# A change to a kernel

A Trainium2 kernel in Tile. Each change is traced through the code before it is run; then its result is given, and at the end why.

## The inputs

From the reference program:

~~~python
D_MODEL = 1024
BATCH = 1
SEQ = 1024
DEPTH = 1
N_META = 16
D_MIX = D_MODEL
D_ATTN = D_MIX // 2
D_CONV = D_MIX - D_ATTN
ATTN_HEADS = 4
HEAD_DIM = D_ATTN // (2 * ATTN_HEADS)
V_HEAD_DIM = 2 * HEAD_DIM
ROPE_DIM = HEAD_DIM // 4
ROPE_THETA = 500000.0
CONV_WIDTH = 31
D_FF = 4 * D_MODEL
Q_BLOCK = 128
EPS = 1e-6
N_Q_COLS = ATTN_HEADS * 2 * HEAD_DIM
N_K_COLS = ATTN_HEADS * 2 * HEAD_DIM
N_V_COLS = ATTN_HEADS * V_HEAD_DIM
N_C_COLS = 2 * D_CONV
D_IN = N_Q_COLS + N_K_COLS + N_V_COLS + N_C_COLS
kernel_name = "hymba_diffattn_conformer_hybrid"
_drawn_inputs = setup_inputs
def setup_inputs(seed: int = 0) -> dict:
    key = jax.random.key(seed)
    ks = jax.random.split(key, 20)
    f = jnp.float32
    n = lambda k, shape, s: (jax.random.normal(k, shape, f) * s).astype(f)
    return {
        "x": n(ks[0], (BATCH, SEQ, D_MODEL), 1.0),
        "meta_tokens": n(ks[1], (N_META, D_MODEL), 1.0),
        "norm1_gain": 1.0 + n(ks[2], (DEPTH, D_MODEL), 0.02),
        "w_in": n(ks[3], (DEPTH, D_MODEL, D_IN), D_MODEL ** -0.5),
        "q_norm_gain": 1.0 + n(ks[4], (DEPTH, HEAD_DIM), 0.02),
        "k_norm_gain": 1.0 + n(ks[5], (DEPTH, HEAD_DIM), 0.02),
        "lambda_q1": n(ks[6], (DEPTH, HEAD_DIM), 0.1),
        "lambda_k1": n(ks[7], (DEPTH, HEAD_DIM), 0.1),
        "lambda_q2": n(ks[8], (DEPTH, HEAD_DIM), 0.1),
        "lambda_k2": n(ks[9], (DEPTH, HEAD_DIM), 0.1),
        "subln_gain": 1.0 + n(ks[10], (DEPTH, V_HEAD_DIM), 0.02),
        "conv_w": n(ks[11], (DEPTH, CONV_WIDTH, D_CONV), CONV_WIDTH ** -0.5),
        "conv_b": n(ks[12], (DEPTH, D_CONV), 0.02),
        "conv_ln_gain": 1.0 + n(ks[13], (DEPTH, D_CONV), 0.02),
        "conv_ln_bias": n(ks[14], (DEPTH, D_CONV), 0.02),
        "w_out": n(ks[15], (DEPTH, D_MIX, D_MODEL), D_MIX ** -0.5),
        "norm2_gain": 1.0 + n(ks[16], (DEPTH, D_MODEL), 0.02),
        "w_up": n(ks[17], (DEPTH, D_MODEL, D_FF), D_MODEL ** -0.5),
        "w_down": n(ks[18], (DEPTH, D_FF, D_MODEL), D_FF ** -0.5),
    }
def setup_inputs(seed=0):
    import zlib
    import numpy as np
    out = dict(_drawn_inputs(seed))
    spreads = {}
    factors = {'norm1_gain': 2.851,
     'q_norm_gain': 6.126,
     'k_norm_gain': 5.251,
     'lambda_q1': 4.294,
     'lambda_k2': 8.0,
     'subln_gain': 5.054,
     'conv_b': 4.123,
     'conv_ln_gain': 6.486,
     'conv_ln_bias': 7.658,
     'norm2_gain': 3.51}
    for name, (base, spread) in spreads.items():
        noise = np.random.default_rng([zlib.crc32(name.encode()), seed]).standard_normal(out[name].shape)
        drawn = base * np.exp(spread * noise) if base else spread * noise
        out[name] = __import__('jax').numpy.asarray(drawn.astype(out[name].dtype))
    for name, factor in factors.items():
        out[name] = (out[name] * factor).astype(out[name].dtype)
    return out
~~~

## The kernel

This version passes the check below. Parts that the changes do not touch are left out, as marked.

~~~python
import math
from contextlib import ExitStack
import concourse.bass as bass
import concourse.tile as tile
from concourse import mybir
from concourse.masks import make_identity
from concourse._compat import with_exitstack
F32 = mybir.dt.float32
F32R = mybir.dt.float32r
BF16 = mybir.dt.bfloat16
AF = mybir.ActivationFunctionType
ALU = mybir.AluOpType
AX = mybir.AxisListType
P = 128
D = 1024
NT = 8
NMETA = 16
NPOS = NMETA + NT * P
NH = 4
HD = 64
TAPS = 31
NF = 4096
EPS = 1e-6
NSLOT = 7
MASKED = -1e30
LATER = -200000
LOOK = 2
UQB = 3
FIN = 2
VPOS = 4
SPOS = 6
APOS = 1
CACT = [-4] * 4 + [-1, -1, 0, 0]
VBANK = "xsxsxxxxx"
C0 = 2
CS = 1.0
W0 = 17
AOUT = (21, 21, 22, 23, 24, 25, 26, 27, 28, 29, 31, 32)
KLAG = 1
BLAG = 1
PRI = -150
@with_exitstack
def hybrid_layer_kernel(
# ... lines 44 to 46 left out
    meta: bass.AP,
    w_in: bass.AP,
    q_gain: bass.AP,
    k_gain: bass.AP,
# ... lines 51 to 59 left out
):
    nc = tc.nc
    V, S, T, G = nc.vector, nc.scalar, nc.tensor, nc.gpsimd
    cp = ctx.enter_context(tc.tile_pool(name="cp", bufs=1))
    sp = ctx.enter_context(tc.tile_pool(name="sp", bufs=3))
    big = ctx.enter_context(tc.tile_pool(name="big", bufs=NSLOT))
    dr = ctx.enter_context(tc.tile_pool(name="dr", bufs=1, space=bass.MemoryType.DRAM))
    trp = ctx.enter_context(tc.tile_pool(name="trp", bufs=2, space=bass.MemoryType.PSUM))
    ps_a = tc.tile_pool(name="ps_a", bufs=6, space=bass.MemoryType.PSUM, reuse_waits="tile")
    pa = ps_a.__enter__()
    def slot(shape, dt, name):
        return big.tile(shape, dt, tag="slot", name=name)
    def tmp(shape, dt, name):
        return sp.tile(shape, dt, tag="tmp", name=name, bufs=4)
    def small(shape, name, bufs=2):
        return sp.tile(shape, F32, tag=name, name=name, bufs=bufs)
    def tr_bank(name):
        return trp.tile([P, 4, P], F32, tag="tr", name=name)
    RS = V
    warm = cp.tile([P, 1], F32, tag="warm", name="warm")
    G.memset(warm, 0.0)
    S.activation(warm, warm, AF.Exp)
    ident = cp.tile([P, P], F32, tag="ident", name="ident")
    make_identity(nc, ident)
    identb = cp.tile([P, P], BF16, tag="identb", name="identb")
    V.tensor_copy(identb, ident)
    maskb = cp.tile([P, P], BF16, tag="maskb", name="maskb")
    G.memset(maskb, 0.0)
    G.affine_select(out=maskb, in_=maskb, compare_op=ALU.is_ge, fill=MASKED, base=0,
                    pattern=[[-1, P]], channel_multiplier=1)
    mhalf = cp.tile([P, 8], F32, tag="mhalf", name="mhalf")
    G.memset(mhalf, -0.5)
    def rsqrt_of(dst, ss, eps):
        parts, n = ss.shape
        ms = small([P, 8], "ms", 4)[:parts, :n]
        RS.tensor_scalar(ms, ss, eps, None, ALU.add)
        G.tensor_tensor(out=dst, in0=ms, in1=mhalf[:parts, :n], op=ALU.pow)
    def split(hi, lo, src):
        S.activation(hi, src, AF.Copy)
        V.tensor_tensor(out=lo, in0=src, in1=hi.bitcast(F32), op=ALU.subtract)
    def load_row(w, src, k, gain=None):
        raw = sp.tile([P, 512], F32, tag="raw", name="raw", bufs=4)
        nc.sync.dma_start(raw, src[k * P:(k + 1) * P, :])
        if gain is None:
            split(w[:, 0, k, :], w[:, 1, k, :], raw)
        else:
            g = gain[:, k:k + 1]
            S.activation(w[:, 0, k, :], raw, AF.Identity, scale=g)
            V.scalar_tensor_tensor(w[:, 1, k, :], raw, g, w[:, 0, k, :].bitcast(F32), ALU.mult, ALU.subtract)
    def load_half(src, name, gain=None, pool=None):
        w = (pool or wpool[0]).tile([P, 2, 4, 512], F32R, tag="slot", name=name)
        for k in range(4):
            load_row(w, src, k, gain)
        return w
    def load_in(g):
        return [load_half(w_in[512 * hf:512 * hf + 512, 512 * g:512 * g + 512], f"w{g}{hf}", gains[:, 0, 4 * hf:4 * hf + 4])
                for hf in range(2)]
    wpool = [None]
    wp_a = tc.tile_pool(name="wp_a", bufs=3, reuse_waits="tile")
    wpool[0] = wp_a.__enter__()
    cv_pool = tc.tile_pool(name="cv_pool", bufs=1, side="right", reuse_waits="tile")
    cvp = cv_pool.__enter__()
    xm = cp.tile([P, 2, 8, NMETA], F32R, tag="xm", name="xm")
    mraw = slot([NMETA, D], F32, "mraw")
    nc.sync.dma_start(mraw, meta)
    xs = [slot([P, 4, D], F32, f"xs{g}") for g in range(2)]
    for t in range(2):
        nc.sync.dma_start(xs[0][:, t, :], x[t * P:(t + 1) * P, :])
    gains = cp.tile([P, 2, 8], F32, tag="gains", name="gains")
    nc.sync.dma_start(gains, ngains)
# ... lines 130 to 132 left out
    def xcol(t):
        return 4 + P * (t % 2)
    def norm_tile(src, parts, dst):
        ss = small([P, 1], "ss")
        junk = sp.tile([P, D], BF16, tag="tmp", name="junk", bufs=4)
# ... lines 138 to 141 left out
        for hf in range(2):
# ... lines 143 to 146 left out
            dst(hf, bank)
    def meta_dst(hf, bank):
        split(xm[:, 0, 4 * hf:4 * hf + 4, :], xm[:, 1, 4 * hf:4 * hf + 4, :], bank[:, :, :NMETA])
    norm_tile(mraw, NMETA, meta_dst)
# ... lines 151 to 154 left out
    def x_tile(t):
        def tok_dst(hf, bank):
            c0 = xcol(t)
            split(xT[t // 2][:, 0, 4 * hf:4 * hf + 4, c0:c0 + P],
                  xT[t // 2][:, 1, 4 * hf:4 * hf + 4, c0:c0 + P], bank)
        norm_tile(xs[t // 4][:, t % 4, :], P, tok_dst)
    x_tile(0)
    x_tile(1)
    wu = [load_in(3)]
# ... lines 164 to 167 left out
    cvec = cp.tile([P, 4, 4], F32, tag="cvec", name="cvec")
    nc.sync.dma_start(cvec, cols)
    cw = cvp.tile([P, 4, TAPS], F32, tag="cw", name="cw")
    nc.sync.dma_start(cw, taps)
    V.tensor_scalar(cw, cw, 0.5, None, ALU.mult)
    lnh = cp.tile([P, 2, 4], F32, tag="lnh", name="lnh")
    V.tensor_scalar(lnh[:, 0, :], cvec[:, :, 1], 0.5, None, ALU.mult)
    V.tensor_scalar(lnh[:, 1, :], cvec[:, :, 2], 0.5, None, ALU.mult)
    gsub = cp.tile([P, 1], F32, tag="gsub", name="gsub")
    V.tensor_scalar(gsub, cvec[:, 0, 3:4], (1.0 - 0.2) * P ** 0.5, None, ALU.mult)
    gq = tmp([P, HD], F32, "gq")
    gk = tmp([P, HD], F32, "gk")
    nc.sync.dma_start(gq, q_gain.partition_broadcast(P))
    nc.sync.dma_start(gk, k_gain.partition_broadcast(P))
    rtab = tmp([P, 9, 2, 8], F32, "rtab")
    nc.sync.dma_start(rtab, rope)
    qtab = cp.tile([P, 9, 2, 16], F32, tag="qtab", name="qtab")
    ktab = cp.tile([P, 9, 2, 16], F32, tag="ktab", name="ktab")
    for tab, g in ((qtab, gq), (ktab, gk)):
        for half in range(2):
            gh = g[:, 8 * half:8 * half + 8].unsqueeze(1).broadcast_to([P, 9, 8])
            V.tensor_tensor(out=tab[:, :, 0, 8 * half:8 * half + 8], in0=rtab[:, :, 0, :], in1=gh, op=ALU.mult)
            V.tensor_tensor(out=tab[:, :, 1, 8 * half:8 * half + 8], in0=rtab[:, :, 1, :], in1=gh, op=ALU.mult)
        V.tensor_scalar(tab[:, :, 1, 8:16], tab[:, :, 1, 8:16], -1.0, None, ALU.mult)
    V.tensor_scalar(qtab, qtab, HD ** 0.5, None, ALU.mult)
    gqk = cp.tile([P, HD], F32, tag="gqk", name="gqk")
    V.memset(gqk, 1.0)
    V.tensor_tensor(out=gqk[:, 16:], in0=gq[:, 16:], in1=gk[:, 16:], op=ALU.mult)
    V.tensor_scalar(gqk[:, 16:], gqk[:, 16:], HD ** 0.5, None, ALU.mult)
    lraw = tmp([P, 4, HD], F32, "lraw")
    nc.sync.dma_start(lraw, lams.partition_broadcast(P))
    lpr = tmp([P, 2, HD], F32, "lpr")
    V.tensor_tensor(out=lpr, in0=lraw[:, 0:2, :], in1=lraw[:, 2:4, :], op=ALU.mult)
    lsum = cp.tile([P, 2], F32, tag="lsum", name="lsum")
    V.tensor_reduce(lsum, lpr, axis=AX.X, op=ALU.add)
    lexp = cp.tile([P, 2], F32, tag="lexp", name="lexp")
    S.activation(lexp, lsum, AF.Exp)
    nlam = cp.tile([P, 1], F32, tag="nlam", name="nlam")
    V.tensor_tensor(out=nlam, in0=lexp[:, 1:2], in1=lexp[:, 0:1], op=ALU.subtract)
    V.tensor_scalar(nlam, nlam, -(0.8 - 0.6 * math.exp(-0.3 * 0)), None, ALU.add)
    NK = NPOS // 2
    KO = NMETA // 2
    csum = cvp.tile([P, 4, 15], F32, tag="csum", name="csum")
    V.tensor_tensor(out=csum, in0=cw[:, :, 30:1:-2], in1=cw[:, :, 29::-2], op=ALU.add)
    cb2 = cvp.tile([P, 4], F32, tag="cb2", name="cb2")
    V.tensor_scalar(cb2, cvec[:, :, 0], 2.0, None, ALU.mult)
    yt = cvp.tile([P, 4, NPOS], F32, tag="yt", name="yt")
    def fir(dst, src, k0, tap, n, bias):
        if bias is None:
            S.activation(dst, src[:, k0:NK], AF.Copy, scale=tap(0))
        else:
            S.activation(dst, src[:, k0:NK], AF.Identity, bias=bias, scale=tap(0))
        for d in range(1, n):
            lo = max(k0, d)
            o = dst[:, lo - k0:]
            V.scalar_tensor_tensor(o, src[:, lo - d:NK - d], tap(d), o, ALU.mult, ALU.add)
    def conv(j):
        hb = yt[:, j, :].rearrange("p (s k) -> p s k", s=2)
        with tc.high_priority(offset=LATER):
            def even(d):
                return cw[:, j, TAPS - 1 - 2 * d:TAPS - 2 * d]
            def odd(d):
                return cw[:, j, TAPS - 2 - 2 * d:TAPS - 1 - 2 * d]
            def both(d):
                return csum[:, j, d:d + 1] if d < 15 else even(d)
            xs_ = cvp.tile([P, NK], F32, tag="cx", name="cx")
            V.tensor_tensor(out=xs_, in0=hb[:, 0, :], in1=hb[:, 1, :], op=ALU.add)
            ca = cvp.tile([P, NK - KO], F32, tag="ca", name="ca")
            cb = cvp.tile([P, NK - KO + 1], F32, tag="cb", name="cb")
            cc = cvp.tile([P, NK - KO], F32, tag="cc", name="cc")
            fir(ca, hb[:, 0, :], KO, even, 16, cvec[:, j, 0:1])
            fir(cb, hb[:, 1, :], KO - 1, odd, 15, None)
            fir(cc, xs_, KO, both, 16, cb2[:, j:j + 1])
            y = yt[:, j, 0:D].rearrange("p (k s) -> p k s", s=2)
            V.tensor_tensor(out=y[:, :, 0], in0=ca, in1=cb[:, 0:NK - KO], op=ALU.add)
            V.tensor_tensor(out=cc, in0=cc, in1=ca, op=ALU.subtract)
            V.tensor_tensor(out=y[:, :, 1], in0=cc, in1=cb[:, 1:], op=ALU.subtract)
    def three(ps, st, mv, first, last):
        T.matmul(ps, st[0], mv[0], start=first, stop=False)
        T.matmul(ps, st[0], mv[1], start=False, stop=False)
        T.matmul(ps, st[1], mv[0], start=False, stop=last)
    for jp in range(2):
        if jp == 1:
            wu.append(load_in(4))
        w = wu[jp]
        order = [(0, 0), (0, 1)] if jp == 0 else []
        order += [(c, jj) for jj in range(2) for c in range(4) if (c, jj) not in order]
        for c, jj in order:
            pu = []
            for ag in range(2):
                ps = pa.tile([P, 512], F32, tag="mm", name="pu")[:, :260]
                f0 = 256 * jj + P * ag
                for k in range(8):
                    wk = w[k // 4]
                    three(ps, (wk[:, 0, k % 4, f0:f0 + P], wk[:, 1, k % 4, f0:f0 + P]),
                          (xT[c][:, 0, k, :], xT[c][:, 1, k, :]), k == 0, k == 7)
                pu.append(ps)
            th = tmp([P, 260], F32, "th")
            S.activation(th, pu[1], AF.Tanh, scale=0.5)
            for n0, n1, k0 in ((4, 260, KO + P * c), (0, 4, 2 * c)):
                dst = yt[:, 2 * jp + jj, :].rearrange("p (s k) -> p k s", s=2)[:, k0:k0 + (n1 - n0) // 2, :]
                V.scalar_tensor_tensor(dst, th[:, n0:n1].rearrange("p (k s) -> p k s", s=2), 1.0,
                                       pu[0][:, n0:n1].rearrange("p (k s) -> p k s", s=2), ALU.add, ALU.mult)
            if c == 3:
                conv(2 * jp + jj)
    def proj(w, t, bank=None):
        n = NMETA if t is None else P
        ps = (pa.tile([P, 512], F32, tag="mm", name="pq") if bank is None else bank)[:n, :]
        for k in range(8):
            if t is None:
                st = (xm[:, 0, k, :], xm[:, 1, k, :])
            else:
                c0 = xcol(t)
                st = (xT[t // 2][:, 0, k, c0:c0 + P], xT[t // 2][:, 1, k, c0:c0 + P])
            wk = w[k // 4]
            three(ps, st, (wk[:, 0, k % 4, :], wk[:, 1, k % 4, :]), k == 0, k == 7)
        return ps
    def sumsq(ps, n):
        ss = small([P, 8], "ss8")
        for g in range(8):
            junk = sp.tile([P, HD], BF16, tag="junk", name="junk3", bufs=2)
            S.activation(junk[:n], ps[:, g * HD:(g + 1) * HD], AF.Square, accum_out=ss[:n, g:g + 1])
        return ss
    def rope_inplace(v, tab, tt, n):
        m1 = tmp([P, 2, 8, 16], F32, "rot")
        for ab in range(2):
            V.tensor_tensor(out=m1[:n, ab], in0=v[:, :, 0:16],
                            in1=tab[:n, tt, ab, :].unsqueeze(1).broadcast_to([n, 8, 16]), op=ALU.mult)
        V.tensor_tensor(out=v[:, :, 0:8], in0=m1[:n, 0, :, 0:8], in1=m1[:n, 1, :, 8:16], op=ALU.add)
        V.tensor_tensor(out=v[:, :, 8:16], in0=m1[:n, 0, :, 8:16], in1=m1[:n, 1, :, 0:8], op=ALU.add)
    wk_ = load_in(1)
    kst = [slot([P, 4, NPOS], F32R, f"kst{hp}") for hp in range(2)]
    kpend = []
    kn_pool = tc.tile_pool(name="kn_pool", bufs=2, side="right", reuse_waits="tile")
    knp = kn_pool.__enter__()
    def k_front(tt):
        n = NMETA if tt == 0 else P
        ps = proj(wk_, None if tt == 0 else tt - 1)
        ss = sumsq(ps, n)
        rk = small([P, 8], "rk")
        rsqrt_of(rk[:n], ss[:n], HD * EPS)
        kn = knp.tile([P, 512], F32, tag="kn", name="kn", bufs=KLAG + 1)[:n]
        kv = kn.rearrange("p (g d) -> p g d", d=HD)
        V.tensor_tensor(out=kv, in0=ps.rearrange("p (g d) -> p g d", d=HD),
                        in1=rk[:n].unsqueeze(2).broadcast_to([n, 8, HD]), op=ALU.mult)
        rope_inplace(kv, ktab, tt, n)
        return tt, kn
    def k_back(tt, kn):
        n = NMETA if tt == 0 else P
        c0 = 0 if tt == 0 else NMETA + P * (tt - 1)
        for hp in range(2):
            kt = knp.tile([P, 2, 4, HD], F32R, tag="kt", name="kt", bufs=2)[:n]
            src = kn.rearrange("p (a h c d) -> p a h c d", a=2, h=2, c=2)[:, hp]
            split(kt[:, :, 0::3, :], kt[:, :, 1:3, :], src)
            bank = tr_bank("ktr")
            ktf = kt.bitcast(F32).rearrange("p h b d -> p (h b d)")
            for q in range(4):
                T.transpose(bank[:, q, :n], ktf[:, q * P:(q + 1) * P], ident[:n, :n])
            S.activation(kst[hp][:, :, c0:c0 + n], bank[:, :, :n], AF.Copy)
# ... lines 327 to 334 left out
    r8 = cp.tile([P, NT, 8], F32, tag="r8", name="r8")
    for t in range(NT):
        ps = proj(wq_, t)
        ss = sumsq(ps, P)
        rsqrt_of(r8[:, t, :], ss, HD * EPS)
        qv = qs[:, t, :].rearrange("p (g d) -> p g d", d=HD)
        V.tensor_tensor(out=qv, in0=ps.rearrange("p (g d) -> p g d", d=HD),
                        in1=gqk.unsqueeze(1).broadcast_to([P, 8, HD]), op=ALU.mult)
        V.tensor_tensor(out=qv[:, :, 0:1], in0=qv[:, :, 0:1], in1=qv[:, :, 0:1], op=ALU.max)
        rope_inplace(qv, qtab, t + 1, P)
    wv_ = load_in(2)
    vs, mc = [], []
    ps_a.__exit__(None, None, None)
    ps_b = tc.tile_pool(name="ps_b", bufs=2, space=bass.MemoryType.PSUM, reuse_waits="tile")
    pb = ps_b.__enter__()
    st_pool = tc.tile_pool(name="st_pool", bufs=1, side="right", reuse_waits="tile")
    stp = st_pool.__enter__()
    def xbank(name):
        return pb.tile([P, 4, P], F32, tag="x", name=name, bufs=2).rearrange("p a b -> p (a b)")
    def vbank(t):
        if VBANK[t] == "x":
            return xbank("pv")
        return pb.tile([P, 1024], F32, tag="s", name="pv")[:, :512]
    def conv_norm(t):
        cs = slice(t * P, (t + 1) * P)
        bank = tr_bank("ctr")
        for j in range(4):
            T.transpose(bank[:, j, :], yt[:, j, cs], ident)
        flat = bank.rearrange("p a b -> p (a b)")
        st6 = small([P, 6], "st6")
        V.bn_stats(st6, flat)
        mv = small([P, 2], "mv")
        V.bn_aggr(mv, st6)
        rs = small([P, 1], "rs")
        rsqrt_of(rs, mv[:, 1:2], EPS)
        V.tensor_scalar(yt[:, :, cs], bank, mv[:, 0:1], rs[:, 0:1], ALU.subtract, ALU.mult)
    def conv_act(hf, j):
        if j == 0:
            mc.append(slot([P, 2, 4, 512], F32R, f"mc{hf}"))
        bank = tr_bank("ctr2")
        for q in range(4):
            t = 4 * hf + q
            T.transpose(bank[:, q, :], yt[:, j, t * P:(t + 1) * P], ident)
        flat = bank.rearrange("p a b -> p (a b)")
        y = tmp([P, 512], F32, "y")
        S.activation(y, flat, AF.Identity, bias=lnh[:, 1, j:j + 1], scale=lnh[:, 0, j:j + 1])
        th = tmp([P, 512], F32, "th2")
        S.activation(th, y, AF.Tanh)
        V.scalar_tensor_tensor(y, th, 1.0, y, ALU.add, ALU.mult)
        split(mc[hf][:, 0, j, :], mc[hf][:, 1, j, :], y)
    ma = [None, None]
    l0s = small([P, NT, NH], "l0s", bufs=1)
    state = {}
    def qstack(i, h, pool=None):
        qt = sp.tile([P, 384], F32R, tag="raw", name="qt", bufs=4)
        qsrc = qs[:, i, h * P:(h + 1) * P].rearrange("p (c d) -> p c d", c=2)
        qt_dup = qt[:, 0:256].rearrange("p (c b d) -> p c b d", c=2, b=2)
        qt_lo = qt[:, 256:384].rearrange("p (c d) -> p c d", c=2)
        S.activation(qt_dup, qsrc.unsqueeze(2).broadcast_to([P, 2, 2, HD]), AF.Copy)
        V.tensor_tensor(out=qt_lo, in0=qsrc, in1=qt_dup[:, :, 0, :].bitcast(F32), op=ALU.subtract)
        qtf = qt.bitcast(F32)
        bank = pb.tile([P, 4, P], F32, tag="x", name="qtr", bufs=2)
        for q in range(3):
            T.transpose(bank[:, q, :], qtf[:, q * P:(q + 1) * P], ident)
        uq = pool.tile([P, 3, P], F32R, tag="uq0", name="uq0") if pool else ap.tile([P, 3, P], F32R, tag="uq", name="uq", bufs=UQB)
        S.activation(uq, bank[:, 0:3, :], AF.Copy)
        return uq
    def scores(i, h, uq, pool=None):
        nkeys = NMETA + P * (i + 1)
        pt = (pool.tile([P, 2, NPOS], F32, tag="pt0", name="pt0") if pool
              else ap.tile([P, 2, NPOS], F32, tag="pt", name="pt", bufs=3))
        l1 = small([P, 1], "l1", 4)
        for c in range(2):
            g = 2 * h + c
            kt = kst[h // 2][:, 2 * (h % 2) + c, :]
            rows = slice(64 * c, 64 * c + 64)
            lsum_ = l0s[:, i, h:h + 1] if c == 0 else l1
            def score(ps, k0, k1):
                diag = k1 == nkeys
                T.matmul(ps, uq[:, c, :], kt[:, k0:k1], start=True, stop=False)
                T.matmul(ps, uq[rows, 2, :], kt[rows, k0:k1], start=False, stop=not diag)
                if diag:
                    T.matmul(ps[:, k1 - k0 - P:k1 - k0], identb, maskb, start=False, stop=True)
            sps = pb.tile([P, 1024], F32, tag="s", name="sps")
            lead = 0
            mx = small([P, 2], "mx", 4)
            bias = small([P, 1], "bias", 4)
            if nkeys > 1024:
                lead = NMETA
                msp = tr_bank("msp")[:, 0, :NMETA]
                score(msp, 0, NMETA)
                V.tensor_reduce(mx[:, 1:2], msp, axis=AX.X, op=ALU.max)
            nmain = nkeys - lead
            if nmain <= 512:
                base = 0
                score(sps[:, 0:nmain], lead, nkeys)
            else:
                hfw = nmain // 2
                base = 512 - hfw
                score(sps[:, base:512], lead, lead + hfw)
                score(sps[:, 512:512 + hfw], lead + hfw, nkeys)
            smain = sps[:, base:base + nmain]
            V.tensor_reduce(mx[:, 0:1], smain, axis=AX.X, op=ALU.max)
            if lead:
                V.tensor_tensor(out=mx[:, 0:1], in0=mx[:, 0:1], in1=mx[:, 1:2], op=ALU.max)
            V.scalar_tensor_tensor(bias, mx[:, 0:1], -1.0, r8[:, i, g:g + 1], ALU.mult, ALU.mult)
            S.activation(pt[:, c, lead:nkeys], smain, AF.Exp, bias=bias[:, 0:1], scale=r8[:, i, g:g + 1],
                         accum_out=lsum_)
            if lead:
                le = small([P, 1], "le")
                S.activation(pt[:, c, 0:lead], msp, AF.Exp, bias=bias[:, 0:1], scale=r8[:, i, g:g + 1],
                             accum_out=le)
                V.tensor_tensor(out=lsum_, in0=lsum_, in1=le, op=ALU.add)
        return pt, l1
    def mix(i, h, pt, l1):
        nkeys = NMETA + P * (i + 1)
        rc = small([P, 1], "rc")
        V.reciprocal(rc, l1)
        V.scalar_tensor_tensor(rc, l0s[:, i, h:h + 1], nlam[:, 0:1], rc, ALU.mult, ALU.mult)
        a = pt[:, 0, 0:nkeys]
        V.scalar_tensor_tensor(a, pt[:, 1, 0:nkeys], rc[:, 0:1], a, ALU.mult, ALU.add)
        u = ap.tile([P, 2, 9, P], F32R, tag="u", name="u")
        groups = [[0]] + [list(range(b, min(b + 4, i + 2))) for b in range(1, i + 2, 4)]
# ... lines 458 to 466 left out
    def values(i, h, u):
# ... lines 468 to 471 left out
        ops = pb.tile([P, 4, P], F32, tag="x", name="ops", bufs=2).rearrange("p a b -> p (a b)")[:, :256]
# ... lines 473 to 477 left out
        ob = ap.tile([P, P], F32, tag="ob", name="ob")
        S.activation(ob, ops[:, P:2 * P], AF.Copy)
        V.tensor_tensor(out=osb[:, h, :], in0=ops[:, 0:P], in1=ob, op=ALU.add)
        S.activation(ob, osb[:, h, :], AF.Square, accum_out=oss[:, h:h + 1])
    def finish(i, osb, oss):
        if i % 4 == 3:
            ma[i // 4] = (aux if i == 7 else big).tile([P, 2, NH, 512], F32R, tag="slot", name=f"ma{i // 4}")
        r0 = small([P, NH], "r0")
        V.reciprocal(r0, l0s[:, i, :])
        V.tensor_tensor(out=oss, in0=oss, in1=r0, op=ALU.mult)
        V.tensor_tensor(out=oss, in0=oss, in1=r0, op=ALU.mult)
        sr = small([P, NH], "sr")
        rsqrt_of(sr, oss, P * EPS)
        V.tensor_tensor(out=sr, in0=sr, in1=r0, op=ALU.mult)
        V.tensor_tensor(out=osb, in0=osb, in1=sr.unsqueeze(2).broadcast_to([P, NH, P]), op=ALU.mult)
        bank = tr_bank("otr")
# ... lines 494 to 500 left out
    def wout(e, nh, rows):
        if 0 in rows:
            pool = aux if e == 1 or nh == 0 else big
            state[e, nh] = pool.tile([P, 2, 4, 512], F32R, tag="slot", name=f"wo{e}{nh}")
        for k in rows:
            load_row(state[e, nh], w_out[512 * e:512 * e + 512, 512 * nh:512 * nh + 512], k)
    def half_out(pool, m, w, t):
        if pool is pb:
            ps = pb.tile([P, 4, P], F32, tag="x", name="po", bufs=2).rearrange("p a b -> p (a b)")
        else:
            ps = pool.tile([P, 512], F32, tag="mm", name="po")
        cs = slice((t % 4) * P, (t % 4) * P + P)
        src = m[t // 4]
        for e in range(4):
            three(ps, (src[:, 0, e, cs], src[:, 1, e, cs]), (w[:, 0, e, :], w[:, 1, e, :]), e == 0, e == 3)
        return ps
    cvo = {}
    def conv_out(t, nh):
        if t == NT - 1:
            wout(1, nh, range(4))
        ps = half_out(pb, mc, state[1, nh], t)
        st = tmp([P, 512], F32, "cvo")
        S.activation(st, ps, AF.Copy)
        cvo[t, nh] = dr.tile([P, 512], F32, tag=f"cvo{t}{nh}", name=f"cvo{t}{nh}")
        nc.sync.dma_start(cvo[t, nh], st)
    h2 = [None, None]
    def attn_out(pool, t, nh):
        if t % 4 == 3 and nh == 0:
            h2[t // 4] = (big if t == 7 else aux).tile([P, 4, D], F32, tag="slot", name=f"h2{t // 4}")
        hs = h2[t // 4][:, t % 4, 512 * nh:512 * nh + 512]
        nc.sync.dma_start(hs, x[t * P:(t + 1) * P, 512 * nh:512 * nh + 512])
        cr = sp.tile([P, 512], F32, tag="raw", name="cr", bufs=4)
        nc.sync.dma_start(cr, cvo[t, nh])
        ps = half_out(pool, ma, state[0, nh], t)
        V.tensor_tensor(out=hs, in0=hs, in1=cr, op=ALU.add)
        V.tensor_tensor(out=hs, in0=hs, in1=ps, op=ALU.add)
    uqs, pend = [], []
    for t in range(NT):
        ps = proj(wv_, t, vbank(t))
        if t % 4 == 0:
            vs.append(slot([P, 4, NH, 2, P], F32R, f"vs{t // 4}"))
        dst = vs[t // 4][:, t % 4]
        split(dst[:, :, 0, :], dst[:, :, 1, :], ps.rearrange("p (h e) -> p h e", h=NH))
        if t == VPOS:
            for tt in range(NT):
                conv_norm(tt)
        if t == SPOS:
            uqs.append(qstack(7, 0, stp))
            pend.append(scores(7, 0, uqs.pop(0), stp))
        for k in range(8):
            if CACT[k] == t - 10:
                conv_act(k // 4, k % 4)
    psm = proj(wv_, None, vbank(NT))
    wp_a.__exit__(None, None, None)
    at_pool = tc.tile_pool(name="at_pool", bufs=2, reuse_waits="tile")
    ap = at_pool.__enter__()
    vm = ap.tile([NMETA, NH, 2, P], F32R, tag="vm", name="vm", bufs=1)
    split(vm[:, :, 0, :], vm[:, :, 1, :], psm.rearrange("p (h e) -> p h e", h=NH))
    units = [(i, h) for i in reversed(range(NT)) for h in range(NH)]
    fill_at = {}
    for k, (t, nh) in enumerate([(t, nh) for nh in range(2) for t in reversed(range(NT))]):
        fill_at.setdefault(C0 + int(k * CS), []).append((conv_out, t, nh))
    for k in range(8):
        fill_at.setdefault(W0 + k // 2, []).append((wout, 0, k // 4, [k % 4]))
    for k, n in enumerate(AOUT):
        fill_at.setdefault(n, []).append((attn_out, pb, 7 - k // 2, k % 2))
    mixed, done, aux = [], [], None
    for n in range(-LOOK, len(units) + BLAG):
        for m in ([n + LOOK + 1] if n > -LOOK else [1]):
            if m < len(units):
                uqs.append(qstack(*units[m]))
        if 0 < n + LOOK < len(units):
            pend.append(scores(*units[n + LOOK], uqs.pop(0)))
        for k in range(8):
            if CACT[k] == n:
                conv_act(k // 4, k % 4)
        if n == APOS:
            st_pool.__exit__(None, None, None)
            cv_pool.__exit__(None, None, None)
            aux = ctx.enter_context(tc.tile_pool(name="aux", bufs=2, side="right", reuse_waits="tile"))
        if n < 0:
            continue
        if n < len(units):
            mixed.append(mix(*units[n], *pend.pop(0)))
        if n >= BLAG:
# ... lines 586 to 596 left out
    wpool[0] = ctx.enter_context(tc.tile_pool(name="wp_b", bufs=3, reuse_waits="tile"))
    pcm = ctx.enter_context(tc.tile_pool(name="ps_c", bufs=6, space=bass.MemoryType.PSUM, reuse_waits="tile"))
    hn = [None, None]
    def norm2(t):
# ... lines 601 to 605 left out
        junk = sp.tile([P, D], BF16, tag="tmp", name="junk2", bufs=4)
        S.activation(junk, hv, AF.Square, accum_out=ss)
# ... lines 608 to 627 left out
    NB = NF // 512
    def load_up(b):
        return [load_half(w_up[512 * hf:512 * hf + 512, 512 * b:512 * b + 512], f"wup{hf}",
                          gains[:, 1, 4 * hf:4 * hf + 4]) for hf in range(2)]
    def load_down(b):
        return [load_half(w_down[512 * b:512 * b + 512, 512 * nh:512 * nh + 512], f"wdn{nh}",
                          pool=aux if nh else None) for nh in range(2)]
    wup = load_up(0)
    wdn = load_down(0)
    for b in range(NB):
        at = [None, None]
        for c in (1, 0):
            dst = big.tile([P, 2, 4, 512], F32R, tag="slot", name=f"at{c}")
            at[c] = dst
            for f in range(4):
                ps = pcm.tile([P, 512], F32, tag="mm", name="pf")
# ... lines 644 to 655 left out
        for t in reversed(range(NT)):
# ... lines 657 to 659 left out
            for nh in range(2):
                ps = pcm.tile([P, 512], F32, tag="mm", name="pd")
# ... lines 662 to 669 left out
def kernel(**inputs):
# ... lines 671 to 674 left out
    w_in = f["w_in"][0]
# ... lines 676 to 682 left out
    wu = w_in[:, 1536:].reshape(D, 2, 4, P).transpose(0, 2, 1, 3).reshape(D, 1024)
# ... lines 684 to 707 left out
    for name, a in arrs:
        a = np.ascontiguousarray(a)
        arrays[f"in_{name}"] = a
        args.append(nc.dram_tensor(f"in_{name}", a.shape, mybir.dt.from_np(a.dtype), kind="ExternalInput").ap())
    args.append(nc.dram_tensor("out_0", (NT * P, D), F32, kind="ExternalOutput").ap())
# ... lines 713 to 717 left out
~~~

## The check

Each version is built for the chip and then run in the instruction-level simulator with its race detector on. The run must end, and the outputs must be finite and agree with the reference within bounds. A version can fail by a data race, a semaphore race, a deadlock, NaN or inf, wrong values, a read of memory that it has not written, or a refusal by the build. The simulator fills memory that was never written with NaN and refuses most reads of bytes that still belong to an earlier tile. Tile gives a tile its slot at its first write; tiles of one tag take their slots in the order in which the code first writes them, while other ready work may be reordered; a deadlock over slots is found when the kernel is built.

## Change 1, to the kernel above

~~~diff
--- before.py
+++ after.py
@@ -26,7 +26,7 @@
 LATER = -200000
 LOOK = 2
 UQB = 3
-FIN = 2
+FIN = 3
 VPOS = 4
 SPOS = 6
 APOS = 1
@@ -37,6 +37,10 @@
 W0 = 17
 AOUT = (21, 21, 22, 23, 24, 25, 26, 27, 28, 29, 31, 32)
 KLAG = 1
+KACT = False
+YD = 2
+LNS = (0, 1, 2, 3)
+CSP = 3
 BLAG = 1
 PRI = -150
 @with_exitstack
@@ -75,7 +79,7 @@
         return sp.tile(shape, F32, tag=name, name=name, bufs=bufs)
     def tr_bank(name):
         return trp.tile([P, 4, P], F32, tag="tr", name=name)
-    RS = V
+    RS = G
     warm = cp.tile([P, 1], F32, tag="warm", name="warm")
     G.memset(warm, 0.0)
     S.activation(warm, warm, AF.Exp)
@@ -111,9 +115,9 @@
         for k in range(4):
             load_row(w, src, k, gain)
         return w
-    def load_in(g):
-        return [load_half(w_in[512 * hf:512 * hf + 512, 512 * g:512 * g + 512], f"w{g}{hf}", gains[:, 0, 4 * hf:4 * hf + 4])
-                for hf in range(2)]
+    def load_in(g, pools=(None, None)):
+        return [load_half(w_in[512 * hf:512 * hf + 512, 512 * g:512 * g + 512], f"w{g}{hf}",
+                          gains[:, 0, 4 * hf:4 * hf + 4], pools[hf]) for hf in range(2)]
     wpool = [None]
     wp_a = tc.tile_pool(name="wp_a", bufs=3, reuse_waits="tile")
     wpool[0] = wp_a.__enter__()
@@ -181,8 +185,10 @@
     nc.sync.dma_start(gk, k_gain.partition_broadcast(P))
     rtab = tmp([P, 9, 2, 8], F32, "rtab")
     nc.sync.dma_start(rtab, rope)
-    qtab = cp.tile([P, 9, 2, 16], F32, tag="qtab", name="qtab")
-    ktab = cp.tile([P, 9, 2, 16], F32, tag="ktab", name="ktab")
+    tab_pool = tc.tile_pool(name="tab_pool", bufs=1, side="right", reuse_waits="tile")
+    tbp = tab_pool.__enter__()
+    qtab = tbp.tile([P, 9, 2, 16], F32, tag="qtab", name="qtab")
+    ktab = tbp.tile([P, 9, 2, 16], F32, tag="ktab", name="ktab")
     for tab, g in ((qtab, gq), (ktab, gk)):
         for half in range(2):
             gh = g[:, 8 * half:8 * half + 8].unsqueeze(1).broadcast_to([P, 9, 8])
@@ -212,43 +218,48 @@
     cb2 = cvp.tile([P, 4], F32, tag="cb2", name="cb2")
     V.tensor_scalar(cb2, cvec[:, :, 0], 2.0, None, ALU.mult)
     yt = cvp.tile([P, 4, NPOS], F32, tag="yt", name="yt")
-    def fir(dst, src, k0, tap, n, bias):
+    def fir(dst, src, k0, tap, n, bias, ka, kb):
         if bias is None:
-            S.activation(dst, src[:, k0:NK], AF.Copy, scale=tap(0))
+            S.activation(dst[:, ka - k0:kb - k0], src[:, ka:kb], AF.Copy, scale=tap(0))
         else:
-            S.activation(dst, src[:, k0:NK], AF.Identity, bias=bias, scale=tap(0))
+            S.activation(dst[:, ka - k0:kb - k0], src[:, ka:kb], AF.Identity, bias=bias, scale=tap(0))
         for d in range(1, n):
-            lo = max(k0, d)
-            o = dst[:, lo - k0:]
-            V.scalar_tensor_tensor(o, src[:, lo - d:NK - d], tap(d), o, ALU.mult, ALU.add)
-    def conv(j):
+            lo = max(ka, d)
+            o = dst[:, lo - k0:kb - k0]
+            V.scalar_tensor_tensor(o, src[:, lo - d:kb - d], tap(d), o, ALU.mult, ALU.add)
+    cab = {}
+    def conv_taps(j, ka, kb, which):
         hb = yt[:, j, :].rearrange("p (s k) -> p s k", s=2)
+        def even(d):
+            return cw[:, j, TAPS - 1 - 2 * d:TAPS - 2 * d]
+        def odd(d):
+            return cw[:, j, TAPS - 2 - 2 * d:TAPS - 1 - 2 * d]
+        def both(d):
+            return csum[:, j, d:d + 1] if d < 15 else even(d)
         with tc.high_priority(offset=LATER):
-            def even(d):
-                return cw[:, j, TAPS - 1 - 2 * d:TAPS - 2 * d]
-            def odd(d):
-                return cw[:, j, TAPS - 2 - 2 * d:TAPS - 1 - 2 * d]
-            def both(d):
-                return csum[:, j, d:d + 1] if d < 15 else even(d)
-            xs_ = cvp.tile([P, NK], F32, tag="cx", name="cx")
-            V.tensor_tensor(out=xs_, in0=hb[:, 0, :], in1=hb[:, 1, :], op=ALU.add)
-            ca = cvp.tile([P, NK - KO], F32, tag="ca", name="ca")
-            cb = cvp.tile([P, NK - KO + 1], F32, tag="cb", name="cb")
-            cc = cvp.tile([P, NK - KO], F32, tag="cc", name="cc")
-            fir(ca, hb[:, 0, :], KO, even, 16, cvec[:, j, 0:1])
-            fir(cb, hb[:, 1, :], KO - 1, odd, 15, None)
-            fir(cc, xs_, KO, both, 16, cb2[:, j:j + 1])
-            y = yt[:, j, 0:D].rearrange("p (k s) -> p k s", s=2)
-            V.tensor_tensor(out=y[:, :, 0], in0=ca, in1=cb[:, 0:NK - KO], op=ALU.add)
-            V.tensor_tensor(out=cc, in0=cc, in1=ca, op=ALU.subtract)
-            V.tensor_tensor(out=y[:, :, 1], in0=cc, in1=cb[:, 1:], op=ALU.subtract)
+            if ka == 0:
+                cab[j] = [cvp.tile([P, NK - KO + o], F32, tag=n, name=n) for n, o in (("ca", 0), ("cb", 1), ("cc", 0))]
+            ca, cb, cc = cab[j]
+            if "a" in which:
+                fir(ca, hb[:, 0, :], KO, even, 16, cvec[:, j, 0:1], max(ka, KO), kb)
+            if "b" in which:
+                fir(cb, hb[:, 1, :], KO - 1, odd, 15, None, max(ka, KO - 1), kb)
+            if "c" in which:
+                xs_ = cvp.tile([P, NK], F32, tag="cx", name="cx")
+                V.tensor_tensor(out=xs_, in0=hb[:, 0, :], in1=hb[:, 1, :], op=ALU.add)
+                fir(cc, xs_, KO, both, 16, cb2[:, j:j + 1], KO, NK)
+                y = yt[:, j, 0:D].rearrange("p (k s) -> p k s", s=2)
+                V.tensor_tensor(out=y[:, :, 0], in0=ca, in1=cb[:, 0:NK - KO], op=ALU.add)
+                V.tensor_tensor(out=cc, in0=cc, in1=ca, op=ALU.subtract)
+                V.tensor_tensor(out=y[:, :, 1], in0=cc, in1=cb[:, 1:], op=ALU.subtract)
     def three(ps, st, mv, first, last):
         T.matmul(ps, st[0], mv[0], start=first, stop=False)
         T.matmul(ps, st[0], mv[1], start=False, stop=False)
         T.matmul(ps, st[1], mv[0], start=False, stop=last)
     for jp in range(2):
-        if jp == 1:
-            wu.append(load_in(4))
+        if jp == 0:
+            wu.append(load_in(4, (None, big)))
+            wk_ = load_in(1, (big, None))
         w = wu[jp]
         order = [(0, 0), (0, 1)] if jp == 0 else []
         order += [(c, jj) for jj in range(2) for c in range(4) if (c, jj) not in order]
@@ -268,8 +279,9 @@
                 dst = yt[:, 2 * jp + jj, :].rearrange("p (s k) -> p k s", s=2)[:, k0:k0 + (n1 - n0) // 2, :]
                 V.scalar_tensor_tensor(dst, th[:, n0:n1].rearrange("p (k s) -> p k s", s=2), 1.0,
                                        pu[0][:, n0:n1].rearrange("p (k s) -> p k s", s=2), ALU.add, ALU.mult)
+            j = 2 * jp + jj
             if c == 3:
-                conv(2 * jp + jj)
+                conv_taps(j, 0, NK, "abc")
     def proj(w, t, bank=None):
         n = NMETA if t is None else P
         ps = (pa.tile([P, 512], F32, tag="mm", name="pq") if bank is None else bank)[:n, :]
@@ -295,7 +307,6 @@
                             in1=tab[:n, tt, ab, :].unsqueeze(1).broadcast_to([n, 8, 16]), op=ALU.mult)
         V.tensor_tensor(out=v[:, :, 0:8], in0=m1[:n, 0, :, 0:8], in1=m1[:n, 1, :, 8:16], op=ALU.add)
         V.tensor_tensor(out=v[:, :, 8:16], in0=m1[:n, 0, :, 8:16], in1=m1[:n, 1, :, 0:8], op=ALU.add)
-    wk_ = load_in(1)
     kst = [slot([P, 4, NPOS], F32R, f"kst{hp}") for hp in range(2)]
     kpend = []
     kn_pool = tc.tile_pool(name="kn_pool", bufs=2, side="right", reuse_waits="tile")
@@ -308,8 +319,12 @@
         rsqrt_of(rk[:n], ss[:n], HD * EPS)
         kn = knp.tile([P, 512], F32, tag="kn", name="kn", bufs=KLAG + 1)[:n]
         kv = kn.rearrange("p (g d) -> p g d", d=HD)
-        V.tensor_tensor(out=kv, in0=ps.rearrange("p (g d) -> p g d", d=HD),
-                        in1=rk[:n].unsqueeze(2).broadcast_to([n, 8, HD]), op=ALU.mult)
+        if KACT:
+            for g in range(8):
+                S.activation(kv[:, g, :], ps[:, g * HD:(g + 1) * HD], AF.Identity, scale=rk[:n, g:g + 1])
+        else:
+            V.tensor_tensor(out=kv, in0=ps.rearrange("p (g d) -> p g d", d=HD),
+                            in1=rk[:n].unsqueeze(2).broadcast_to([n, 8, HD]), op=ALU.mult)
         rope_inplace(kv, ktab, tt, n)
         return tt, kn
     def k_back(tt, kn):
@@ -345,6 +360,7 @@
     wv_ = load_in(2)
     vs, mc = [], []
     ps_a.__exit__(None, None, None)
+    tab_pool.__exit__(None, None, None)
     ps_b = tc.tile_pool(name="ps_b", bufs=2, space=bass.MemoryType.PSUM, reuse_waits="tile")
     pb = ps_b.__enter__()
     st_pool = tc.tile_pool(name="st_pool", bufs=1, side="right", reuse_waits="tile")
@@ -355,9 +371,13 @@
         if VBANK[t] == "x":
             return xbank("pv")
         return pb.tile([P, 1024], F32, tag="s", name="pv")[:, :512]
+    state = {}
     def conv_norm(t):
         cs = slice(t * P, (t + 1) * P)
-        bank = tr_bank("ctr")
+        if t in LNS:
+            bank = pb.tile([P, 8, P], F32, tag="s", name="ctrs")[:, 0:4, :]
+        else:
+            bank = tr_bank("ctr")
         for j in range(4):
             T.transpose(bank[:, j, :], yt[:, j, cs], ident)
         flat = bank.rearrange("p a b -> p (a b)")
@@ -377,14 +397,16 @@
             T.transpose(bank[:, q, :], yt[:, j, t * P:(t + 1) * P], ident)
         flat = bank.rearrange("p a b -> p (a b)")
         y = tmp([P, 512], F32, "y")
-        S.activation(y, flat, AF.Identity, bias=lnh[:, 1, j:j + 1], scale=lnh[:, 0, j:j + 1])
+        if j < YD:
+            V.tensor_scalar(y, flat, lnh[:, 0, j:j + 1], lnh[:, 1, j:j + 1], ALU.mult, ALU.add)
+        else:
+            S.activation(y, flat, AF.Identity, bias=lnh[:, 1, j:j + 1], scale=lnh[:, 0, j:j + 1])
         th = tmp([P, 512], F32, "th2")
         S.activation(th, y, AF.Tanh)
         V.scalar_tensor_tensor(y, th, 1.0, y, ALU.add, ALU.mult)
         split(mc[hf][:, 0, j, :], mc[hf][:, 1, j, :], y)
     ma = [None, None]
     l0s = small([P, NT, NH], "l0s", bufs=1)
-    state = {}
     def qstack(i, h, pool=None):
         qt = sp.tile([P, 384], F32R, tag="raw", name="qt", bufs=4)
         qsrc = qs[:, i, h * P:(h + 1) * P].rearrange("p (c d) -> p c d", c=2)
@@ -398,51 +420,52 @@
             T.transpose(bank[:, q, :], qtf[:, q * P:(q + 1) * P], ident)
         uq = pool.tile([P, 3, P], F32R, tag="uq0", name="uq0") if pool else ap.tile([P, 3, P], F32R, tag="uq", name="uq", bufs=UQB)
         S.activation(uq, bank[:, 0:3, :], AF.Copy)
-        return uq
-    def scores(i, h, uq, pool=None):
+        return uq, bank
+    def scores(i, h, uq, bank, pool=None):
         nkeys = NMETA + P * (i + 1)
         pt = (pool.tile([P, 2, NPOS], F32, tag="pt0", name="pt0") if pool
               else ap.tile([P, 2, NPOS], F32, tag="pt", name="pt", bufs=3))
         l1 = small([P, 1], "l1", 4)
+        lead = NMETA if nkeys > 1024 else 0
+        nmain = nkeys - lead
+        def score(ps, c, k0, k1):
+            kt = kst[h // 2][:, 2 * (h % 2) + c, :]
+            rows = slice(64 * c, 64 * c + 64)
+            diag = k1 == nkeys
+            T.matmul(ps, uq[:, c, :], kt[:, k0:k1], start=True, stop=False)
+            T.matmul(ps, uq[rows, 2, :], kt[rows, k0:k1], start=False, stop=not diag)
+            if diag:
+                T.matmul(ps[:, k1 - k0 - P:k1 - k0], identb, maskb, start=False, stop=True)
+        if lead:
+            msp = bank[:, 3, 0:2 * lead].rearrange("p (c k) -> p c k", c=2)
+            for c in range(2):
+                score(msp[:, c, :], c, 0, lead)
+            mxm = small([P, 2], "mxm", 4)
+            V.tensor_reduce(mxm, msp, axis=AX.X, op=ALU.max)
         for c in range(2):
             g = 2 * h + c
-            kt = kst[h // 2][:, 2 * (h % 2) + c, :]
-            rows = slice(64 * c, 64 * c + 64)
             lsum_ = l0s[:, i, h:h + 1] if c == 0 else l1
-            def score(ps, k0, k1):
-                diag = k1 == nkeys
-                T.matmul(ps, uq[:, c, :], kt[:, k0:k1], start=True, stop=False)
-                T.matmul(ps, uq[rows, 2, :], kt[rows, k0:k1], start=False, stop=not diag)
-                if diag:
-                    T.matmul(ps[:, k1 - k0 - P:k1 - k0], identb, maskb, start=False, stop=True)
             sps = pb.tile([P, 1024], F32, tag="s", name="sps")
-            lead = 0
-            mx = small([P, 2], "mx", 4)
-            bias = small([P, 1], "bias", 4)
-            if nkeys > 1024:
-                lead = NMETA
-                msp = tr_bank("msp")[:, 0, :NMETA]
-                score(msp, 0, NMETA)
-                V.tensor_reduce(mx[:, 1:2], msp, axis=AX.X, op=ALU.max)
-            nmain = nkeys - lead
             if nmain <= 512:
                 base = 0
-                score(sps[:, 0:nmain], lead, nkeys)
+                score(sps[:, 0:nmain], c, lead, nkeys)
             else:
                 hfw = nmain // 2
                 base = 512 - hfw
-                score(sps[:, base:512], lead, lead + hfw)
-                score(sps[:, 512:512 + hfw], lead + hfw, nkeys)
+                score(sps[:, base:512], c, lead, lead + hfw)
+                score(sps[:, 512:512 + hfw], c, lead + hfw, nkeys)
             smain = sps[:, base:base + nmain]
-            V.tensor_reduce(mx[:, 0:1], smain, axis=AX.X, op=ALU.max)
+            mx = small([P, 1], "mx", 4)
+            bias = small([P, 1], "bias", 4)
+            V.tensor_reduce(mx, smain, axis=AX.X, op=ALU.max)
             if lead:
-                V.tensor_tensor(out=mx[:, 0:1], in0=mx[:, 0:1], in1=mx[:, 1:2], op=ALU.max)
-            V.scalar_tensor_tensor(bias, mx[:, 0:1], -1.0, r8[:, i, g:g + 1], ALU.mult, ALU.mult)
+                V.tensor_tensor(out=mx, in0=mx, in1=mxm[:, c:c + 1], op=ALU.max)
+            V.scalar_tensor_tensor(bias, mx, -1.0, r8[:, i, g:g + 1], ALU.mult, ALU.mult)
             S.activation(pt[:, c, lead:nkeys], smain, AF.Exp, bias=bias[:, 0:1], scale=r8[:, i, g:g + 1],
                          accum_out=lsum_)
             if lead:
                 le = small([P, 1], "le")
-                S.activation(pt[:, c, 0:lead], msp, AF.Exp, bias=bias[:, 0:1], scale=r8[:, i, g:g + 1],
+                S.activation(pt[:, c, 0:lead], msp[:, c, :], AF.Exp, bias=bias[:, 0:1], scale=r8[:, i, g:g + 1],
                              accum_out=le)
                 V.tensor_tensor(out=lsum_, in0=lsum_, in1=le, op=ALU.add)
         return pt, l1
@@ -519,8 +542,10 @@
         if t == NT - 1:
             wout(1, nh, range(4))
         ps = half_out(pb, mc, state[1, nh], t)
+        xr = sp.tile([P, 512], F32, tag="raw", name="xr", bufs=4)
+        nc.sync.dma_start(xr, x[t * P:(t + 1) * P, 512 * nh:512 * nh + 512])
         st = tmp([P, 512], F32, "cvo")
-        S.activation(st, ps, AF.Copy)
+        V.tensor_tensor(out=st, in0=xr, in1=ps, op=ALU.add)
         cvo[t, nh] = dr.tile([P, 512], F32, tag=f"cvo{t}{nh}", name=f"cvo{t}{nh}")
         nc.sync.dma_start(cvo[t, nh], st)
     h2 = [None, None]
@@ -528,11 +553,8 @@
         if t % 4 == 3 and nh == 0:
             h2[t // 4] = (big if t == 7 else aux).tile([P, 4, D], F32, tag="slot", name=f"h2{t // 4}")
         hs = h2[t // 4][:, t % 4, 512 * nh:512 * nh + 512]
-        nc.sync.dma_start(hs, x[t * P:(t + 1) * P, 512 * nh:512 * nh + 512])
-        cr = sp.tile([P, 512], F32, tag="raw", name="cr", bufs=4)
-        nc.sync.dma_start(cr, cvo[t, nh])
+        nc.sync.dma_start(hs, cvo[t, nh])
         ps = half_out(pool, ma, state[0, nh], t)
-        V.tensor_tensor(out=hs, in0=hs, in1=cr, op=ALU.add)
         V.tensor_tensor(out=hs, in0=hs, in1=ps, op=ALU.add)
     uqs, pend = [], []
     for t in range(NT):
@@ -540,13 +562,14 @@
         if t % 4 == 0:
             vs.append(slot([P, 4, NH, 2, P], F32R, f"vs{t // 4}"))
         dst = vs[t // 4][:, t % 4]
-        split(dst[:, :, 0, :], dst[:, :, 1, :], ps.rearrange("p (h e) -> p h e", h=NH))
+        pv = ps.rearrange("p (h e) -> p h e", h=NH)
+        split(dst[:, :, 0, :], dst[:, :, 1, :], pv)
         if t == VPOS:
             for tt in range(NT):
                 conv_norm(tt)
         if t == SPOS:
             uqs.append(qstack(7, 0, stp))
-            pend.append(scores(7, 0, uqs.pop(0), stp))
+            pend.append(scores(7, 0, *uqs.pop(0), stp))
         for k in range(8):
             if CACT[k] == t - 10:
                 conv_act(k // 4, k % 4)
@@ -570,7 +593,7 @@
             if m < len(units):
                 uqs.append(qstack(*units[m]))
         if 0 < n + LOOK < len(units):
-            pend.append(scores(*units[n + LOOK], uqs.pop(0)))
+            pend.append(scores(*units[n + LOOK], *uqs.pop(0)))
         for k in range(8):
             if CACT[k] == n:
                 conv_act(k // 4, k % 4)
~~~

### Trace

1. Hunks in order.
   - `FIN` goes 2 to 3. `KACT`, `YD`, `LNS` and `CSP` are new.
   - `RS = G` moves one `tensor_scalar` of `rsqrt_of` to GpSimd.
   - `load_in` takes a pool per half.
   - `qtab`/`ktab` move from `cp` to a right-side `tab_pool`.
   - `fir`/`conv` become `fir(..., ka, kb)`/`conv_taps`.
   - w4 and w1 load at jp 0, one half of each in `big`.
   - `k_front` gains a branch that is off.
   - `tab_pool` exits after `ps_a`.
   - `conv_norm` uses tag "s" for t 0 to 3.
   - `conv_act` does the affine on VectorE for j 0 and 1.
   - `qstack` returns its bank, and `scores` puts the lead scores in columns 384 to 415 of that bank.
   - `conv_out` adds x, and `attn_out` loads only `cvo`.

2. `RS = G`: does GpSimd touch PSUM? The sources are `ss`, `mv[:, 1:2]` and `oss`. The first two come from `small`, in SBUF; `oss` is multiplied by r0 and written by `accum_out`, and its allocation is left out. `ms` is written and then read on GpSimd, partition by partition, with Tile's dependency between them. Legal.

3. `wp_a` (3 slots): w30, w31 and w40 fill it, so w11 is the fourth and needs w30 to go after jp 0. Can that block jp 0? The four `raw` tiles of w11 fill the tag "raw" until w11 is written. The printed jp 0 body uses `pa`, "th" of tag "tmp", and `yt`, and no raw. The next raws are those of wq, which come later. The write of w11 is not ready until w30's release, and ready work may go ahead of it. No cycle.

4. `big` (7 slots): mraw, xs0 and xs1 are printed. The allocation of xT is left out; at [P,2,8,260] it would be 16640 B, the size of kst, and four of those make 7. Next in order are w41 (after mraw's norm), w10 (after xs0), kst0 (after xs1) and kst1. kst1 needs w41 released, by the jp 1 matmuls. Those need `pa` banks, and "mm" tiles of jp 1 are first written before any "pq". So `k_back` waits on jp 1 but jp 1 never waits on `k_back`. A tile for qs would need w10, freed after the ninth K projection, and Q comes later. After that the residents are xT, kst and qs, the same set that V met before, so vs0 waits for xT0 as two V projections finish in separate banks (`VBANK` "x", then "s").

5. `tab_pool`: the writes come after the open, and the last read is `rope_inplace(qv, qtab, t + 1, P)` at t 7, before the exit. Right-side nesting is cv, tab, kn. The exit of `kn_pool` is in left-out lines; the later `cv_pool` exit relies on it having closed. Space: `cp` falls by 2304 B and the right side gains the same 2304 B in the K/Q phase. Later st_pool stands without tab, so this move makes nothing grow. `cvp` tiles made after `tab_pool` opens resemble `cp` tiles (r8) made after `big` and `wp_a` open, so sizing is not closed at the next pool's open.

6. `fir` by hand, NK = 520, KO = 8. For ca: ka 8, kb 520, first write dst[0:512]. d = 1 gives lo 8 and src[7:519]; d = 8 gives src[0:512]; d = 15 gives lo 15, dst[7:512], src[0:505], all 505 long. For cb: k0 7, dst[0:513]; d = 14 gives dst[7:513] from src[0:506], 506 each. For cc: 8 to 520, the same as ca. `cab[j]` is set since ka == 0, and `xs_` is written before the cc call. `y` overwrites `yt` only after `xs_`, ca and cb have read it, and Tile orders that by the tile's history. `cvp` has one slot per tag and conv j ends before j+1 takes it. Equivalent values.

7. `conv_norm` on tag "s": [P,8,P] fp32 is 4096 B, the size of the other "s" tiles. `[:, 0:4, :]` is one 2 KiB bank, so four fp32 transposes fit and `bn_stats` covers 512. The order of "s" is pv1, pv3, ctrs 0 to 3, then two sps. The ctrs wait for the conv at LATER priority, and that conv waits on no V or score tile. V t = 4 to 8 use "x", so they are not behind it. No cycle.

8. `conv_act`: `tensor_scalar` with multiply lnh[0] and add lnh[1] matches scale and bias; one PSUM tensor and two fp32 [P,1] scalars. Legal.

9. Lead scores: the bank holds transposes in q 0 to 2 and msp in q 3. Does `start=True` spoil the uq data? The Trainium skill's PSUM page says that first_mm clears has_written bits over the whole bank, not data. c = 0 does start then accumulate, both done before c = 1 starts, so no open group is cut. For lead, k1 = 16 is not nkeys = 1040, so no mask matmul runs and the second matmul carries stop. The write waits for uq, hence ScalarE has finished reading the bank. `mxm` reads both columns after both groups; the Exp on msp comes after bias, which depends on mx and mxm. No two engines meet in that bank without a dependency, and every read column is written.

10. Holding the bank: "x" has 2 slots and i = 7 covers units 0 to 3. Order: qtr0, pv7, psm, qtr1, qtr2, qtr3, with each qtr(u+1) before scores(u) from u = 1 on. qtr0 stays until scores(0) ends; pv7 and psm share the other slot by turns. scores(0) needs only s banks, kst and st_pool. qtr2 waits for qtr0. At n = 1 the order is qtr4, scores3, mix1, ops0: ops0 needs the slot of qtr3, released by scores3, or that of qtr4, released by its copy into uq. scores3 needs a third `pt` (units 1, 2, 3; bufs 3) and uq3 (UQB 3); neither needs ops0. At n = 2 scores4 needs pt1, freed by mix1, which has u slot two. No cycle in the printed lines. Is the tuple unpacked everywhere? Both calls pass `*uqs.pop(0)`, and pool remains fifth.

11. `conv_out`: xr (SBUF) and ps (PSUM) to st, one PSUM input. cvo is now x plus conv. `attn_out` reads it by DMA into hs, tracked as a DRAM tile, then adds ps; the sum is unchanged. xr is tag raw, taken after wout's four and consumed at once.

12. `FIN`: its use is left out. If it delays `finish` one unit, ma0 comes near n = 23 after the "h21" of n = 21. `big` frees mc1 (last read n = 13), vs1 (i = 4 values, n = 16) and mc0 (n = 17), for wo01, h21 and ma0. attn_out of t 3 at n = 28 and t 2 at n = 31 stay behind their finishes. `state` is still bound before its functions run.

13. No fault was met. The riskiest new access is the lead score in the qtr bank. It is closed by `T.matmul(ps, uq[:, c, :], kt[:, k0:k1], start=True, stop=False)`, which depends on uq and clears bits only, and by the "x" order of step 10. Remaining doubt lies in slot order and the left-out `FIN` use. The forecast is a pass.

Verdict before the run: it passes the check (chance of passing: 84 in 100).

### Result

The version failed with a data race.

~~~text
PsumBankConflict: PSUM bank conflict (core 0): PE WRITE(qtr_3000) and the earlier PE WRITE(qtr_3000) both use PSUM bank 3, partitions 0-31, and nothing orders them: the earlier instruction is PE instruction #1525 and engine PE is only synchronized with PE instructions through #1519. PSUM collision: two Tensor Engine matmuls from different row tiles (stationary operands at SBUF partitions 0 and 64, tiling mode 64x128) write the same PSUM bank quadrant (partitions 0-127 and 0-127) without ordering. The PE array runs different row tiles of one tiling mode concurrently; on trn2 this is NRT error 1004 (PSUM_COLLISION) at 4 or more fp32 columns per matmul and silently wrong sums at 1-2 columns.
Prior Instruction I-3009 :  PE Matmult out=[dt.float32@qtr_3000_set+384:[[512, 128], [1, 16]]] in=[dt.float32r@kst0_1554_set:[[4160, 64], [1, 16]], dt.float32r@uq0_3004_set+256:[[384, 64], [1, 128]]] start_tensor_calc=False stop_tensor_calc=True tile_size=(64, 128) tile_position=(0, 0) 
Current Instruction I-3011 :  PE Matmult out=[dt.float32@qtr_3000_set+400:[[512, 128], [1, 16]]] in=[dt.float32r@kst0_1554_set+267280:[[4160, 64], [1, 16]], dt.float32r@uq0_3004_set+24832:[[384, 64], [1, 128]]] start_tensor_calc=False stop_tensor_calc=True tile_size=(64, 128) tile_position=(64, 0)  update:S[PE_49]+=4
~~~

## Trying a fix

The message names two PE writes to `qtr_3000`, bank 3: I-3009 at column 384 with tile_position (0, 0), and I-3011 at column 400 with tile_position (64, 0). They are the `uq[rows, 2, :]` matmuls of c = 0 and c = 1, whose rows are 0 to 63 and 64 to 127. The change's loop `score(msp[:, c, :], c, 0, lead)` sends both to one bank, and the only reader, the reduce over both columns, comes after the loop. PE is synchronized through #1519 only, so #1525 stays unordered. Formerly each c took its own `tr_bank`. A repair needs a completion wait between the two. A reduce per column inside the loop supplies it and keeps the shared bank. Each main score bank serves one c per tenancy, so no other printed score has this slip.

~~~diff
--- before.py
+++ after.py
@@ -439,8 +439,8 @@
         if lead:
             msp = bank[:, 3, 0:2 * lead].rearrange("p (c k) -> p c k", c=2)
+            mxm = small([P, 2], "mxm", 4)
             for c in range(2):
                 score(msp[:, c, :], c, 0, lead)
-            mxm = small([P, 2], "mxm", 4)
-            V.tensor_reduce(mxm, msp, axis=AX.X, op=ALU.max)
+                V.tensor_reduce(mxm[:, c:c + 1], msp[:, c, :], axis=AX.X, op=ALU.max)
         for c in range(2):
             g = 2 * h + c
~~~

The c = 0 reduce waits for I-3009 to complete, and the first matmul of c = 1 must wait for that reduce, since Tile serializes two engines on one bank of a tensor even at disjoint columns. I-3011 follows that wait. Clearing bits at c = 1 leaves the c = 0 data for its Exp. No tile or slot is added. The risks are that the bank dependency is narrower than supposed, and that later slot reuse or the left-out `FIN` use hides another fault; both look small. Chance of passing: 85 in 100.

The patched version passed the check.

The pass confirms that a VectorE read between the two lead groups supplies the missing order; it was not run on a chip. The patch cures the fault. It gives up the single reduce, and the c = 1 lead matmuls now wait for the c = 0 reduce. "A repair needs a completion wait" is too strong: a separate bank for c = 1 would also do; that was not run. The cause's "the only reader" is false: `S.activation(pt[:, c, 0:lead], msp[:, c, :], AF.Exp` reads it too.

## Why change 1 failed

The Trainium skill's PSUM page gives the rule: different row tiles may not access one bank at the same time, and software must order them. Disjoint columns do not help. Before the change, separate live `tr_bank` tiles for the two c kept them apart.

On a chip, overlapping row tiles give error 1004 at this width of 16 columns. Whether the full-row c = 1 matmul issued between them prevents the overlap is not settled by any skill page; not run.

The trace in hindsight. Step 9 went wrong. For the matmul writes to that bank it asked whether `start=True` spoils data, then wrote "both done before c = 1 starts" and "No two engines meet in that bank without a dependency". The first assumed that TensorE queue order separates the groups; the second counted engines, though the collision is within one engine. The unchanged line `rows = slice(64 * c, 64 * c + 64)`, beside `msp[:, c, :]` in one bank, was enough to see it.

Step 13 named the right access, yet closed it with the full-row `uq[:, c, :]` matmul, not the half-row one that the message names. The patched version showed no second fault.

To carry over. When a change packs outputs of several matmuls into one PSUM bank, list the start partition and the row count of each stationary operand: different row tiles of one tiling mode that write the same quadrant of a bank need separate banks, or a wait or an explicit drain between them, since queue order and disjoint columns do not suffice.
